# A change to a kernel

A Trainium2 kernel in raw Bass. Each change is traced through the code before it is run; then its result is given, and at the end why.

## The inputs

From the reference program:

~~~python
D_MODEL = 1024
BATCH = 1
SEQ = 256
DEPTH = 2
CHUNK = 64
EPS = 1e-6
POOL_WINDOWS = (2, 4, 8, 16)
POOL_GROUP = D_MODEL // 4
POOL_WIDTH = 4 * POOL_GROUP
SGU_LEN = 128
SGU_HEAD_DIM = 128
SGU_WIDTH = D_MODEL
SGU_HEADS = SGU_WIDTH // SGU_HEAD_DIM
GLA_HEADS = 4
GLA_KW = D_MODEL // 2
GLA_VW = D_MODEL
GLA_DK = GLA_KW // GLA_HEADS
GLA_DV = GLA_VW // GLA_HEADS
GLA_RANK = 16
GLA_TAU = 16.0
SB_HEAD_DIM = 128
SB_WIDTH = D_MODEL
SB_HEADS = SB_WIDTH // SB_HEAD_DIM
SB_QBLOCK = 128
EVEN_SIZES = (POOL_WIDTH, SGU_WIDTH, SGU_WIDTH, POOL_WIDTH + SGU_WIDTH)
ODD_SIZES = (GLA_KW, GLA_KW, GLA_VW, GLA_RANK, SB_WIDTH, SB_WIDTH, SB_WIDTH, GLA_VW + SB_WIDTH)
EVEN_IN = sum(EVEN_SIZES)
ODD_IN = sum(ODD_SIZES)
EVEN_MIX = POOL_WIDTH + SGU_WIDTH
ODD_MIX = GLA_VW + SB_WIDTH
N_EVEN = (DEPTH + 1) // 2
N_ODD = DEPTH // 2
DEPTH_2 = 1
HEAD_DIM = 64
ATTN_GROUPS = ((128, 1), (512, 4), (2048, 16))
N_GROUPS = len(ATTN_GROUPS)
ATTN_HEADS_PER_GROUP = 4
Q_BLOCK = 128
def setup_inputs(seed=0):
    out = dict(first_inputs(seed))
    for name, value in second_inputs(seed + 1).items():
        if name != "x":
            out[name + "_2"] = value
    return out
def setup_inputs(seed=0):
    import zlib
    import numpy as np
    out = dict(_drawn_inputs(seed))
    spreads = {}
    factors = {'pool_scale': 3.112,
     'sgu_norm_g': 7.547,
     'gla_gate_b': 7.145,
     'gla_norm_g': 6.054,
     'rwkv_k_k_2': 40.212,
     'rwkv_k_a_2': 3.747,
     'rwkv_ln_w_2': 4.226,
     'rwkv_ln_b_2': 4.034,
     'mix_post_norm_2': 4.131,
     'ffn_pre_norm_2': 12.21,
     'ffn_post_norm_2': 20.811,
     'ple_post_norm_2': 25.306}
    for name, (base, spread) in spreads.items():
        noise = np.random.default_rng([zlib.crc32(name.encode()), seed]).standard_normal(out[name].shape)
        drawn = base * np.exp(spread * noise) if base else spread * noise
        out[name] = __import__('jax').numpy.asarray(drawn.astype(out[name].dtype))
    for name, factor in factors.items():
        out[name] = (out[name] * factor).astype(out[name].dtype)
    return out
~~~

## The kernel

This version passes the check below. Parts that the changes do not touch are left out, as marked.

~~~python
from contextlib import ExitStack
import numpy as np
import concourse.bass as bass
from concourse import mybir
from concourse.alu_op_type import AluOpType as ALU
ACT = mybir.ActivationFunctionType
AX = mybir.AxisListType
F32 = mybir.dt.float32
F32R = mybir.dt.float32r
U32 = mybir.dt.uint32
P = 128
T = 256
D = 1024
KD = D // P
UNIT = 2048
CB = 256
# ... lines 17 to 28 stand in the diff
AT_G, AT_H, HD = 3, 4, 64
AT_W = AT_H * HD
AT_SPANS = ((128, 1), (512, 4), (2048, 16))
RW_H, RW_C, RW_B = 8, 128, 64
LEVELS = 5
# ... lines 34 to 36 left out
LOG_EXP, SIGMOID = "natural_log_exp_and_others", "sigmoid_and_others"
# ... lines 38 to 86 left out
CONST_PLACES = [layout([(k, constants()[k].shape[1]) for k in ph]) for ph in PHASES]
# ... lines 88 to 94 left out
WORK, SPARE = 58, 100
# ... lines 96 to 103 left out
E_ = dict(v=0, a=8, lev1=17, lev2=26, u=35, wraw=43, wt=47, bb=51, sq=0, h=35, vsq=35, sg=26, yt=30, z=34, inv=SPARE + 8)
O_ = dict(q=0, ki=4, sqq=8, skk=16, svv=24, sb=32, sg=40, yt=44, sq=8, h=16,
          k=SPARE, v=SPARE + 4, kt=SPARE + 12, t1=SPARE + 16, la=SPARE + 20, e=SPARE + 24, sqt=SPARE + 28,
          rs=SPARE + 30, glr=SPARE + 31, st=SPARE + 16, att=SPARE + 22)
def program(nc, ins, consts, out):
    x_in = ins["x"].rearrange("a (n p) d -> p (a n) d", p=P)
    out_t = out.rearrange("a (n p) d -> p (a n) d", p=P)
    units, jobs, schedule, ada_count = [], {}, [], [0]
    def unit(w, k0, nk, c0, nc_, ada=None):
        units.append(dict(src=w[k0 * P:(k0 + nk) * P, c0:c0 + nc_].rearrange("(k p) n -> p k n", p=P),
                          nk=nk, n=nc_, ada=ada, order=len(units), index=sum(u["ada"] is None for u in units)))
        return len(units) - 1
    def job(name, kind, i, layout_, unit_list, nk, x0, ready, col=0, k0=0, blocks=(P, P), x_of=None):
        steps = [(u, k0 + k, x_of[n * nk + k] if x_of else x0 + n * nk + k) for n, u in enumerate(unit_list) for k in range(nk)]
        jobs[name, i] = dict(order=len(jobs), kind=kind, i=i, layout=layout_, steps=steps, ready=ready, col=col,
                             blocks=blocks, name=name)
        schedule.append(("job", (name, i)))
# ... lines 121 to 123 left out
    def finish(name, i):
        schedule.append(("evacuate", (name, i)))
    def proj(name, kind, w, c0, n, x0, ready, layout_="F", kparts=1):
        for i in range(n):
            us = [unit(w, KD * kp, KD, c0 + i * CB, CB) for kp in range(kparts)]
            job(name, kind, i, layout_, us, KD, x0, ready)
    def step(name, i=None):
        schedule.append(("step", (name, i)))
    def ada(layer, part, i):
        c0 = part * D + i * CB
        schedule.append(("ada", unit(ins["ada_w"][layer], 0, KD, c0, CB, ada=(layer, c0 // P, ada_count[0]))))
        ada_count[0] += 1
    even_w, odd_w, w2nd = ins["even_in_w"][0], ins["odd_in_w"][0], ins["w_in_2"][0]
    HR = lambda n: (lambda xc: ("operand_ready", 8 * n + xc + 1))
# ... lines 138 to 159 stand in the diff
    for i in range(4):
        job("eu", "copy", i, "F", [unit(even_w, 0, KD, 1024 + i * CB, CB)], KD, 0, HR(0))
        step("windows", i)
    for i in range(4):
        step("sgu_z", i)
        job("egb", "gate", i, "F", [unit(even_w, 0, KD, 4096 + i * CB, CB)], KD, 0, HR(0))
    pool_u = unit(ins["pool_w"][0].rearrange("g c d -> (g c) d"), 0, 8, 0, CB)
    for g in range(4):
        job("pool", "pool", g, "F", [pool_u], 2, 8 + 2 * g, lambda xc: ("p_lo", 1), k0=2 * g)
        jobs["pool", g]["late"] = True
    even("ega", "gate", even_w, 3072)
    step("ada_gate")
    for i in range(4):
        us = [unit(ins["even_out_w"][0], KD * kp, KD, i * CB, CB) for kp in (1, 0)]
# ... lines 174 to 178 left out
    def odd(name, kind, c0, i, layout_="F", n=CB, blocks=(P, P)):
# ... lines 180 to 201 left out
    for n, (name, kind, c0, i) in enumerate(order):
# ... lines 203 to 217 left out
    def second(name, kind, c0, i, layout_="F", n=CB, blocks=(P, P)):
# ... lines 219 to 225 left out
    def ahead():
        name, kind, c0, i, lay = attn.pop(0)
# ... lines 228 to 231 left out
        jobs[name, i] = dict(order=len(jobs), kind=name, i=i, name=name, steps=[])
# ... lines 233 to 235 left out
        for _ in range(n):
# ... lines 237 to 314 left out
        for part in ("u", "t"):
# ... lines 316 to 412 left out
    with ctx:
        def sb(name, shape, dt=F32):
            return ctx.enter_context(nc.sbuf_tensor(name, shape, dt))
        sems = {}
        def S(name):
            if name not in sems:
                sems[name] = ctx.enter_context(nc.semaphore(name))
            return sems[name]
# ... lines 421 to 424 left out
        cst = sb("cst", [P, CONST_PLACES[0][1]])
# ... lines 426 to 428 left out
        ada_c = sb("ada_c", [P, 2, 24])
        mod = sb("mod", [P, 2, KD])
        silu_c = sb("silu_c", [P, KD])
# ... lines 432 to 435 left out
        h_hi = sb("h_hi", [P, KD, T], F32R)
# ... lines 437 to 441 left out
        PJ = [ctx.enter_context(nc.psum_tensor(f"pj{i}", [P, 512], F32)) for i in range(NBANK)]
        m_all = ctx.enter_context(nc.psum_tensor("m_all", [P, 4, 512], F32))
        M = [m_all[:, i, :] for i in range(4)]
# ... lines 445 to 448 left out
        def K(name):
            for ph, (places, _) in enumerate(CONST_PLACES):
                if name in places:
                    a, n = places[name]
                    return (cst, flat(E_["inv"], 4), cst_phase, cst_phase)[ph][:, a:a + n]
            raise KeyError(name)
        def vec(name, i=0, n=1):
            places, half = (ROWS_A, 0) if name in ROWS_A else (ROWS_B, 1)
            return cols[:, half, places[name][0] + i:places[name][0] + i + n]
        def bc(ap, n, at=1):
            shape = list(ap.shape)
            return ap.unsqueeze(at).broadcast_to(shape[:at] + [n] + shape[at:])
        def operand(part, xc):
            h, y = ((h_hi, y_hi), (h_lo, y_lo))[part]
            return h[:, xc, :] if xc < KD else y[:, xc - KD, :]
        def ring(u):
            return u if u < EARLY[0] else u - len(EARLY)
        def raw_of(u):
            if u in EARLY:
                return flat(8 + 8 * (u - EARLY[0]), 8)
            return raw[:, ring(u) % RAW, :]
        def unit_sem(u):
            return S(f"early_loaded{u}") if u in EARLY else S(f"unit_loaded{ring(u) % RAW}")
        def unit_loaded(eng, u):
            eng.wait_ge(unit_sem(u), 16 if u in EARLY else 16 * (ring(u) // RAW + 1))
        def evacuated(eng, key):
            n = jobs[key]["order"]
            eng.wait_ge(S(f"evacuated{n % NBANK}"), n // NBANK + 1)
        def projected(eng, key):
            eng.wait_ge(S("projected"), jobs[key]["projected"])
        def split_done(eng, i):
            eng.wait_ge(S(f"split{i % SPL}"), i // SPL + 1)
        def bank_of(key):
            return PJ[jobs[key]["order"] % NBANK]
        def done_reading(ins_, key):
            ins_.then_inc(S(f"evacuated{jobs[key]['order'] % NBANK}"), 1)
        for k in range(4):
            S(f"evacuated{k}")
# ... lines 487 to 506 left out
        ada_acc = (flat(55, 1), s0_flat)
# ... lines 508 to 515 left out
        one_less_mu = small[:, 46:60]
# ... lines 517 to 559 left out
        def normed_at(n):
            return ar((E_["h"], O_["h"], S_["h"], S_["h"], S_["h"])[n], 8)
# ... lines 562 to 570 left out
        def run(steps, job_part, split_to, part, ada_part=None):
# ... lines 572 to 595 left out
        def _(sp):
            sp.dma_start(c_rows, ins["c"].rearrange("a (n p) -> (a n) p", p=P)).then_inc(S("c_in"), 16)
            at_ring = {ring(u): u for u in range(len(units)) if u not in EARLY}
            for u, un in enumerate(units):
                if u not in EARLY and ring(u) >= RAW:
# ... lines 601 to 603 left out
                    else:
                        n = old["ada"][2]
                        if n in ADA_PE:
                            sp.wait_ge(S("ada_used"), n + 1)
                        else:
                            sp.wait_ge(S("ada_acc"), ADA_DVE.index(n) + 1)
# ... lines 610 to 613 left out
            def link(ins_):
                count[0] += 1
                ins_.then_inc(S(name), 1)
                eng.wait_ge(S(name), count[0])
            return link
        @block.gpsimd
        def _(pool):
            pool.memset(small_zero, 0.0).then_inc(S("scalars_set"), 1)
# ... lines 622 to 628 stand in the diff
        @block.scalar
        def _(act):
            link = chainer(act, "act_chain")
            act.dma_start(cst[:, :], consts[:, CONST_AT[0]:CONST_AT[1]]).then_inc(S("const_in"), 16)
            act.dma_start(ar(0, 8).rearrange("p (n c) t -> p n (c t)", n=2), x_in).then_inc(S("x_in"), 16)
            def load_all_rows():
                act.wait_ge(S("rows_zero"), 1)
                n = 0
                def load_rows(half, r, src):
                    act.dma_start(rows[r:r + src.shape[0], half, 0:src.shape[1]], src).then_inc(S("rows_loaded"), 16)
                for half, places in ((0, ROWS_A), (1, ROWS_B)):
                    for name, (r, nr) in places.items():
                        a = ins[name]
                        if name == "rwkv_mu_2":
                            load_rows(half, r, a[0:1, 0:1536].rearrange("a (n p) -> (a n) p", p=P))
                            load_rows(half, r + 12, a[0:1, 1536:1600])
                            load_rows(half, r + 13, a[0:1, 1600:1696])
                            n += 3
                            continue
                        if name == "gla_norm_g":
                            a = a.rearrange("a h (n p) -> (a h n) p", p=P)
                        elif name == "rwkv_r_k_2":
                            a = a.rearrange("a (b h) d -> (a b) (h d)", h=2)
                        elif len(a.shape) == 1:
                            a = a.rearrange("(n p) -> n p", p=P)
                        else:
                            a = a.rearrange("a (n p) -> (a n) p", p=P)
                        load_rows(half, r, a)
                        n += 1
                assert n == N_ROW_LOADS, n
            next_split = [0]
            def split_to(end):
                while next_split[0] < min(end, len(split_units)):
                    i = next_split[0]
                    next_split[0] += 1
                    u, n = split_units[i]["order"], split_units[i]["nk"] * split_units[i]["n"]
                    unit_loaded(act, u)
                    if i >= SPL:
                        act.wait_ge(S("projected"), split_units[i - SPL]["visited"])
                    nc.scalar.activation(w_hi[:, i % SPL, 0:n], raw_of(u)[:, 0:n], ACT.Copy).then_inc(S("split_hi"), 1)
            def squares(n, src, sq, wait, behind=None):
                for q in range(4):
                    wait(act, q)
                    nc.scalar.activation(ar(sq + 2 * q, 2), src[:, 2 * q:2 * q + 2, :], ACT.Square).then_inc(S("squares"), 1)
                if behind:
                    behind()
                act.wait_ge(S("sum_sq"), n + 1)
                link(nc.scalar.activation(rstd[:, :], M[0][:, 0:T], ACT.Ln, bias=eps_col, scale=1.0 / D))
                nc.scalar.activation(rstd[:, :], rstd[:, :], ACT.Exp, scale=-0.5).then_inc(S("rstd"), 1)
            def upper(n):
                for k in range(KD):
                    act.wait_ge(S("normed"), 8 * n + k + 1)
                    nc.scalar.activation(h_hi[:, k, :], normed_at(n)[:, k, :], ACT.Copy).then_inc(S("operand_hi"), 1)
            def load_x():
                act.wait_ge(S("c_turned"), 1)
                nc.scalar.activation(silu_c[:, :], PJ[0][:, 0:KD], ACT.Silu).then_inc(S("silu_c"), 1)
                for q in range(4):
                    act.wait_ge(S("x_turned"), q + 1)
                    nc.scalar.activation(x[:, 2 * q:2 * q + 2, :], M[q][:, :].rearrange("p (c t) -> p c t", c=2), ACT.Copy).then_inc(S("x_ready"), 1)
            def later_consts():
                act.wait_ge(S("x_ready"), 4)
                act.dma_start(w_raw, ins["sgu_w"][0].rearrange("h t s -> t h s")).then_inc(S("sgu_in"), 16)
                act.dma_start(b_all, ins["sgu_b"][0].rearrange("h t -> (h t)").partition_broadcast(P).rearrange("p (h t) -> p h t", h=8)).then_inc(S("sgu_in"), 16)
                act.dma_start(flat(E_["inv"], 4), consts[:, CONST_AT[1]:CONST_AT[2]]).then_inc(S("inv_in"), 16)
                act.dma_start(cst_phase[:, 0:CONST_PLACES[2][1]], consts[:, CONST_AT[2]:CONST_AT[3]]).then_inc(S("odd_const_in"), 16)
                act.dma_start(gate_w, ins["gla_gate_w"][0]).then_inc(S("gate_w_in"), 16)
            def params():
                act.wait_ge(S("params_turned"), 1)
# ... lines 697 to 709 stand in the diff
                act.wait_ge(S("sb_y"), SB_H)
                act.wait_ge(S("gla_states"), GLA_H)
                act.dma_start(cst_phase[:, 0:CONST_PLACES[3][1]], consts[:, CONST_AT[3]:CONST_AT[4]]).then_inc(S("late_in"), 16)
                act.dma_start(lora[0:32, 0, :], ins["rwkv_w2_2"][0]).then_inc(S("late_in"), 16)
                act.dma_start(lora[32:64, 0, :], ins["rwkv_a2_2"][0]).then_inc(S("late_in"), 16)
                act.dma_start(lora[0:96, 1, :], ins["rwkv_g2_2"][0]).then_inc(S("late_in"), 16)
                act.preload_act_table_set(LOG_EXP)
                squares(2, x, O_["sq"], lambda e, q: evacuated(e, ("oo", q)))
            def sgu_v():
                for tt in range(2):
                    for i in range(4):
                        evacuated(act, ("ev", i))
                    if tt == 1:
                        act.wait_ge(S("v_sq"), 1)
                    nc.scalar.activation(flat(E_["vsq"], 4), v_tok[:, tt, :], ACT.Square, accum_out=small[:, tt:tt + 1]).then_inc(S("v_sq"), 1)
                act.wait_ge(S("v_sq"), 2)
                link(nc.scalar.activation(small[:, 2:4], small[:, 0:2], ACT.Ln, bias=eps_col, scale=1.0 / D))
                nc.scalar.activation(small[:, 4:6], small[:, 2:4], ACT.Exp, scale=-0.5).then_inc(S("v_rstd"), 1)
            def windows(part):
# ... lines 729 to 731 left out
                nc.scalar.activation(y_hi[:, 0:8, :], lev[0][:, :, PAD:], ACT.Copy).then_inc(S("p_hi"), 1)
            def gla_z():
                for h in range(GLA_H):
                    act.wait_ge(S("gla_z"), h // 2 + 1)
                    nc.scalar.activation(ar(O_["la"] + h), M[h // 2][:, (h % 2) * T:(h % 2 + 1) * T].unsqueeze(1), ACT.Identity,
                                         bias=vec("gla_gate_b", h)).then_inc(S("gla_la"), 1)
# ... lines 738 to 740 left out
                nc.scalar.activation(flat(O_["t1"], 4), flat(O_["t1"], 4), ACT.Ln, bias=1.0).then_inc(S("gla_l1p"), 1)
            def gla_decay():
                act.wait_ge(S("gla_cum"), 1)
                nc.scalar.activation(flat(O_["e"], 4), flat(O_["la"], 4), ACT.Exp, scale=1 / GLA_TAU).then_inc(S("gla_exp"), 1)
                act.wait_ge(S("gla_t1_free"), 1)
                nc.scalar.activation(flat(O_["t1"], 4), flat(O_["la"], 4), ACT.Exp, scale=-1 / GLA_TAU).then_inc(S("gla_exp"), 1)
                act.wait_ge(S("gla_rest"), 1)
                nc.scalar.activation(flat(O_["t1"], 4), flat(O_["t1"], 4), ACT.Exp, scale=1 / GLA_TAU).then_inc(S("gla_exp"), 1)
            def gla_kt():
                for b in range(2):
                    act.wait_ge(S("gla_kt_turned"), b + 1)
                    nc.scalar.activation(flat(O_["kt"] + 2 * b, 2), M[b][:, :], ACT.Copy).then_inc(S("gla_kt"), 1)
            def gla_o(h):
                act.wait_ge(S("gla_o_done"), h + 1)
                nc.scalar.activation(GO(h), M[2][:, :].rearrange("p (c t) -> p c t", c=2), ACT.Copy).then_inc(S("gla_o"), 1)
# ... lines 756 to 758 left out
            def gla_n(h):
# ... lines 760 to 763 left out
                nc.scalar.activation(flat(O_["rs"], 1), flat(O_["rs"], 1), ACT.Exp, scale=-0.5).then_inc(S("gla_rs"), 1)
            def sb_z(h):
# ... lines 766 to 769 left out
                scale = float(P) ** -0.5
# ... lines 771 to 776 left out
            def sb_c(h):
# ... lines 778 to 781 left out
            def sb_o(h):
# ... lines 783 to 846 left out
            def gn_var():
# ... lines 848 to 852 left out
                nc.scalar.activation(flat(S_["grs2"], 4), flat(S_["grs2"], 4), ACT.Exp, scale=-0.5).then_inc(S("gn_rs"), 1)
            def gn_mean():
                nc.scalar.activation(xx[0:96, 1, :], xx[0:96, 1, :], ACT.Sigmoid).then_inc(S("gate_x"), 1)
            def at_s(n):
                act.wait_ge(S("at_max"), n + 1)
                nc.scalar.activation(sc(n), sc(n), ACT.Exp, bias=small[:, 20 + n:21 + n], accum_out=small[:, 28 + n:29 + n]).then_inc(S("at_exp"), 1)
            def at_t(n):
                act.wait_ge(S("at_turned"), n + 1)
                if n % 2 == 0:
                    nc.scalar.activation(pt(n)[:, 0:384], M[2][:, 0:384], ACT.Copy).then_inc(S("at_pt"), 2)
                else:
                    nc.scalar.activation(pt(n)[:, 0:512], M[2][:, :], ACT.Copy).then_inc(S("at_pt"), 1)
                    nc.scalar.activation(pt(n)[:, 512:768], M[3][:, 0:T], ACT.Copy).then_inc(S("at_pt"), 1)
            def at_o(n):
# ... lines 867 to 869 left out
                nc.scalar.activation(oa[half, h // 2, i * P:(i + 1) * P], M[1][half, T:T + P], ACT.Copy).then_inc(S("at_oa"), 1)
            def mixed(part):
                if part == 0:
# ... lines 873 to 875 left out
                    nc.scalar.activation(h_hi[:, 0:4, :], ar(S_["y"], 4), ACT.Copy).then_inc(S("mixed_hi"), 1)
                    return
                act.wait_ge(S("at_oa"), 2 * AT_H)
                nc.scalar.activation(h_hi[:, 4:6, :], oa, ACT.Copy).then_inc(S("mixed_hi"), 1)
            def root(name, bias=eps_col):
                act.wait_ge(S("sum_sq"), STATS[name][0] + 1)
                link(nc.scalar.activation(rstd[:, :], M[0][:, 0:T], ACT.Ln, bias=bias))
                nc.scalar.activation(rstd[:, :], rstd[:, :], ACT.Exp, scale=-0.5).then_inc(S("rstd"), 1)
            def ffn_pre():
                root("o")
                for k in range(KD):
                    act.wait_ge(S("x_update"), 8 + k + 1)
                    nc.scalar.activation(h_hi[:, k, :], x[:, k, :], ACT.Identity, bias=small_zero, scale=vec("ffn_pre_norm_2", k)).then_inc(S("operand_hi"), 1)
                for q in range(4):
                    nc.scalar.activation(ar(S_["sq"] + 2 * q, 2), x[:, 2 * q:2 * q + 2, :], ACT.Square).then_inc(S("squares"), 1)
            def ple_post():
                act.preload_act_table_set(LOG_EXP)
                root("e")
            def turn_p():
                act.preload_act_table_set(LOG_EXP)
                act.wait_ge(S("p_turned"), 1)
                nc.scalar.activation(flat(S_["p"], 2), M[1][:, :], ACT.Copy).then_inc(S("p_t"), 1)
                act.wait_ge(S("p_t"), 1)
                nc.scalar.activation(y_hi[:, 6:8, :], ar(S_["p"], 2), ACT.Copy).then_inc(S("p_hi"), 1)
            def split_p():
                projected(act, ("fi", 15))
                nc.scalar.activation(h_hi[:, 6:8, :], ar(S_["p"], 2), ACT.Copy).then_inc(S("p_hi"), 1)
            def ple_x():
                root("f", small_zero)
                for k in range(KD):
                    if k == 6:
                        projected(act, ("pe", 3))
                    act.wait_ge(S("x_update"), 16 + k + 1)
# ... lines 909 to 915 stand in the diff
                kind = j["kind"]
                if kind in ("copy", "copy_t", "copy16"):
                    projected(act, key)
                    if kind == "copy":
                        if key[0] == "ea":
                            act.wait_ge(S("pad_zero"), 3)
                            to = a_pad[:, 2 * i:2 * i + 2, PAD:]
                        else:
                            to = ar(dest[key[0]] + 2 * i, 2)
                        fr = b[:, :].rearrange("p (c t) -> p c t", c=2)
                    elif kind == "copy_t":
                        if key[0] == "av":
                            evacuated(act, ("bonus", 1))
                        to = flat(dest[key[0]], 6 if key[0] == "av" else 8).rearrange("p (n d) -> p n d", n=2)[:, :, i * CB:(i + 1) * CB]
                        fr = b[:, :].rearrange("p (c t) -> p c t", c=2)
                    else:
                        to, fr = flat(O_["glr"], 1)[0:16, :], b[0:16, 0:T]
# ... lines 933 to 937 left out
                two = b[:, :].rearrange("p (c t) -> p c t", c=2)
# ... lines 939 to 941 left out
                if kind in ("shifted", "wx"):
                    projected(act, key)
                    for rows_, fb, to, _, keep in shift_parts(*key):
                        nc.scalar.activation(to, b[rows_, fb * T:(fb + 1) * T], ACT.Identity, bias=small_zero[rows_], scale=keep).then_inc(S(f"kept_{key[0]}"), 1)
                if kind == "rope":
# ... lines 947 to 951 left out
                    for g in range(4):
                        to_ = slice(32 * g, 32 * g + 32)
                        fr_ = slice(32 * (g ^ 1), 32 * (g ^ 1) + 32)
                        nc.scalar.activation(sw_[to_, :], b[fr_, :], ACT.Copy).then_inc(S("swapped"), 1)
# ... lines 956 to 961 left out
                if kind == "up" and key[0] == "au":
                    act.wait_ge(S("merged"), i + 1)
                    nc.scalar.activation(y_hi[:, 8 + 2 * i:10 + 2 * i, :], ar(S_["m"] + 2 * i, 2), ACT.Copy).then_inc(S("merged_hi"), 1)
                if kind in ("out", "ffn0", "ple"):
                    projected(act, key)
                    if kind == "out":
                        nc.scalar.activation(ar(S_["osq"] + 2 * i, 2), two, ACT.Square).then_inc(S("squares"), 1)
# ... lines 969 to 999 left out
        def _(dve):
# ... lines 1001 to 1003 left out
            def modulation_part(u):
# ... lines 1005 to 1009 left out
                if n == 0:
                    dve.wait_ge(S("silu_c"), 1)
                if n >= 2:
                    dve.wait_ge(S("ada_used"), ADA_DVE[n - 2] + 1)
# ... lines 1014 to 1019 left out
                i_.then_inc(S("ada_acc"), 1)
# ... lines 1021 to 1023 left out
            def split_to(end):
                u_end = split_units[min(end, len(split_units)) - 1]["order"] + 1
                while next_split[0] < u_end:
                    split_next()
# ... lines 1028 to 1036 left out
            def lower(n, k):
                dve.wait_ge(S("operand_hi"), 8 * n + k + 1)
                V.tensor_tensor(h_lo[:, k, :], normed_at(n)[:, k, :], h_hi[:, k, :].bitcast(F32), ALU.subtract).then_inc(S("operand_ready"), 1)
            scaled = [0]
            before_upto = cst[:, CONST_PLACES[0][0]["before"][0]:CONST_PLACES[0][0]["before"][0] + 2 * P]
            def apply_norm(stat, n, src, dst, gain, shift=None):
                dve.wait_ge(S("rstd"), stat + 1)
                for k in range(KD + 3):
                    if k < KD:
                        V.scalar_tensor_tensor(out=dst[:, k, :], in0=src[:, k, :], scalar=gain(k), in1=rstd[:, :], op0=ALU.mult,
                                               op1=ALU.mult).then_inc(S("normed" if shift is None else "scaled"), 1)
                        scaled[0] += shift is not None
                    if shift is not None and 1 <= k <= KD:
                        dve.wait_ge(S("scaled"), scaled[0] - (k < KD))
                        V.tensor_scalar(dst[:, k - 1, :], dst[:, k - 1, :], shift(k - 1), None, ALU.add).then_inc(S("normed"), 1)
                    if k >= 3:
                        lower(n, k - 3)
# ... lines 1054 to 1093 stand in the diff
                dve.wait_ge(S("rstd"), 3)
                for k in range(KD):
                    V.scalar_tensor_tensor(out=x[:, k, :], in0=x[:, k, :], scalar=vec("final_g", k), in1=rstd[:, :], op0=ALU.mult, op1=ALU.mult).then_inc(S("x_update"), 1)
                dve.wait_ge(S("x_update"), 8)
            def sgu_w():
                dve.wait_ge(S("const_in"), 16)
                for b in range(2):
                    dve.wait_ge(S("sgu_w_turned"), b + 1)
                    V.tensor_tensor(w_t[:, 4 * b:4 * b + 4, :], M[1 + b][:, :].rearrange("p (h t) -> p h t", h=4), bc(K("upto"), 4), ALU.mult).then_inc(S("sgu_w"), 1)
            def sgu_v():
# ... lines 1104 to 1106 left out
            def windows(part):
# ... lines 1108 to 1111 left out
                for g, wd in ((0, 2),) if part == 0 else tuple(enumerate(WINDOWS))[1:] if part == 1 else ():
                    src, to = (lev[1 - g % 2] if g else a_pad), lev[g % 2]
# ... lines 1114 to 1128 left out
            def sgu_z(i):
                evacuated(dve, ("eu", i))
                dve.wait_ge(S("sgu_in"), 32)
                dve.wait_ge(S("sgu_z"), i + 1)
# ... lines 1133 to 1140 left out
            def gla_z():
# ... lines 1142 to 1144 left out
                for h in range(GLA_H):
                    V.tensor_tensor_scan(flat(O_["la"] + h, 1), K("gla_run"), flat(O_["t1"] + h, 1), 0.0, ALU.mult, ALU.add).then_inc(S("gla_cum_h"), 1)
# ... lines 1147 to 1149 left out
            def gla_decay():
# ... lines 1151 to 1163 left out
            def gla_att(h):
# ... lines 1165 to 1176 left out
            def gla_n(h):
# ... lines 1178 to 1185 left out
            def sb_z(h):
# ... lines 1187 to 1259 left out
            def key_unit():
# ... lines 1261 to 1263 left out
                ea = flat(S_["cs"], 4).rearrange("p (b c t) -> p b c t", b=4, c=2)
# ... lines 1265 to 1347 left out
            def mixed(part):
                dve.wait_ge(S("mixed_hi"), part + 1)
                a, b, src = ((0, 4, ar(S_["y"], 4)), (4, 6, oa))[part]
                V.tensor_tensor(h_lo[:, a:b, :], src, h_hi[:, a:b, :].bitcast(F32), ALU.subtract).then_inc(S("mixed_lo"), 1)
            def ffn_pre():
                def low(k):
                    dve.wait_ge(S("operand_hi"), 24 + k + 1)
# ... lines 1355 to 1364 left out
            def ple_x():
                def low(k):
                    dve.wait_ge(S("operand_hi"), 32 + k + 1)
                    V.tensor_tensor(h_lo[:, k, :], x[:, k, :], h_hi[:, k, :].bitcast(F32), ALU.subtract).then_inc(S("operand_ready"), 1)
                dve.wait_ge(S("rstd"), STATS["f"][0])
                add_normed(ar(S_["f"], 8), "ffn_post_norm_2", low)
            def turn_p():
                dve.wait_ge(S("p_hi"), 2)
                V.tensor_tensor(y_lo[:, 6:8, :], ar(S_["p"], 2), y_hi[:, 6:8, :].bitcast(F32), ALU.subtract).then_inc(S("p_lo"), 1)
            def split_p():
                dve.wait_ge(S("p_hi"), 3)
                V.tensor_tensor(h_lo[:, 6:8, :], ar(S_["p"], 2), h_hi[:, 6:8, :].bitcast(F32), ALU.subtract).then_inc(S("p_lo"), 1)
            def ple_post():
                dve.wait_ge(S("rstd"), STATS["e"][0])
                add_normed(ar(S_["e"], 8), "ple_post_norm_2")
            def sb_c(h):
                dve.wait_ge(S("sb_c_done"), h + 1)
                V.scalar_tensor_tensor(out=sbw(3), in0=M[1][:, 0:384], scalar=-1.0, in1=sbw(3), op0=ALU.mult, op1=ALU.add).then_inc(S("sb_arg"), 1)
# ... lines 1383 to 1389 stand in the diff
                kind = j["kind"]
                if kind == "rope":
                    n = ropes.index(key)
                    dve.wait_ge(S("swapped"), 4 * n + 4)
                    to = ar(S_["q" if key[0] == "aq" else "ak"] + 2 * i, 2)
                    sw_ = ar(S_["swap"], 2)
                    done_reading(V.tensor_tensor(to, b[:, :].rearrange("p (c t) -> p c t", c=2), bc(K("cos"), 2), ALU.mult), key)
                    link(V.tensor_tensor(sw_, sw_, bc(K("sin"), 2), ALU.mult))
                    evacuated(dve, key)
                    V.tensor_tensor(to, to, sw_, ALU.add).then_inc(S("roped"), 1)
                if kind == "up":
                    projected(dve, key)
                    two = b[:, :].rearrange("p (c t) -> p c t", c=2)
# ... lines 1403 to 1407 left out
                    else:
# ... lines 1409 to 1411 left out
                        V.tensor_tensor(mm, mm, ga, ALU.add).then_inc(S("merged"), 1)
# ... lines 1413 to 1481 left out
        def _(pe):
            def turn(to, src):
                n = src.shape[0]
                return nc.tensor.transpose(to, src, K("ident")[0:n, 0:n])
            def sum_squares(n, sq):
                for k in range(KD):
                    if k % 2 == 0:
                        pe.wait_ge(S("squares"), 4 * n + k // 2 + 1)
                    m = nc.tensor.matmul(M[0][:, 0:T], K("ones"), ar(sq + k)[:, 0, :], start=(k == 0), stop=(k == KD - 1))
                m.then_inc(S("sum_sq"), 1)
            def load_x():
# ... lines 1493 to 1498 stand in the diff
                    for c in range(2):
                        for tt in range(2):
                            m = turn(M[q][:, c * T + tt * P:c * T + (tt + 1) * P], xt[:, tt, (2 * q + c) * P:(2 * q + c + 1) * P])
                    m.then_inc(S("x_turned"), 1)
            def params():
                pe.wait_ge(S("rows_loaded"), 16 * N_ROW_LOADS)
                turn(PJ[1][:, 0:P], rows[:, 0, :])
                turn(PJ[1][:, P:2 * P], rows[:, 1, :]).then_inc(S("params_turned"), 1)
            def first_sum():
                sum_squares(0, E_["sq"])
            def norm(n):
                if n == 1:
                    sum_squares(1, O_["sq"])
            def final_norm():
                sum_squares(2, O_["sq"])
            def sgu_w():
# ... lines 1515 to 1519 left out
            def sgu_z(i):
                pe.wait_ge(S("v_normed"), 2)
                pe.wait_ge(S("sgu_w"), 2)
# ... lines 1523 to 1527 left out
                m.then_inc(S("sgu_z"), 1)
            def gla_z():
                pe.wait_ge(S("gate_w_in"), 16)
                evacuated(pe, ("glr", 0))
                for h in range(GLA_H):
                    m = nc.tensor.matmul(M[h // 2][:, (h % 2) * T:(h % 2 + 1) * T], gate_w[:, h * P:(h + 1) * P], flat(O_["glr"], 1)[0:16, :], start=True, stop=True)
                    if h % 2:
                        m.then_inc(S("gla_z"), 1)
            def gla_kt():
# ... lines 1537 to 1542 left out
            def gla_att(h):
                if h == 0:
                    pe.wait_ge(S("gla_kt"), 2)
# ... lines 1546 to 1556 left out
            def gla_o(h):
# ... lines 1558 to 1569 left out
            def gla_n(h):
# ... lines 1571 to 1574 left out
                    m = nc.tensor.matmul(M[3][:, 0:T], K("ones"), flat(O_["sqt"] + vh, 1), start=(vh == 0), stop=(vh == 1))
                m.then_inc(S("gla_ss"), 1)
            def sb_z(h):
# ... lines 1578 to 1606 left out
            def ple_post():
# ... lines 1608 to 1688 left out
            def rw_join():
                lower, upper_ = tiles
# ... lines 1691 to 1695 left out
            def rw_joined():
                lower, upper_ = tiles
# ... lines 1698 to 1718 left out
            def solve_u(c):
                pe.wait_ge(S("w0"), c + 1)
                pe.wait_ge(S("rw_cross"), 8)
                lower, upper_ = tiles
# ... lines 1723 to 1727 left out
            def rw_state():
# ... lines 1729 to 1731 left out
                for h, b, half, hs in heads:
                    hd = slice((2 * b + half) * HD, (2 * b + half + 1) * HD)
                    to = M[2][hs, b * HD:(b + 1) * HD]
# ... lines 1735 to 1737 left out
            def solve_y(c):
# ... lines 1739 to 1744 left out
                for h, b, half, hs in heads:
                    hd = slice((2 * b + half) * HD, (2 * b + half + 1) * HD)
                    to = M[3][hs, b * P:(b + 1) * P]
# ... lines 1748 to 1753 left out
            def run_mats(key):
# ... lines 1755 to 1762 left out
                for b in range(4) if n == 0 else (n - 2, n - 1):
                    for half in range(2):
                        hs, to = slice(HD * half, HD * (half + 1)), bank_of(both[half])
# ... lines 1766 to 1824 left out
            def turn_p():
# ... lines 1826 to 1830 left out
            def sb_c(h):
# ... lines 1832 to 1834 left out
                nc.tensor.matmul(M[1][:, 0:384], K("from_here"), sbw(2), start=True, stop=False, skip_group_check=True)
                nc.tensor.matmul(M[1][:, P:2 * P], K("ones"), sbw(2)[:, 2 * P:3 * P], start=False, stop=True, skip_group_check=True).then_inc(S("sb_c_done"), 1)
            def sb_o(h):
                pe.wait_ge(S("sb_w"), h + 1)
                evacuated(pe, ("sv", h // 2))
                if h == 0:
                    pe.wait_ge(S("gla_sq"), GLA_H)
                    pe.wait_ge(S("gla_o"), GLA_H)
                if h >= 1:
                    pe.wait_ge(S("sb_y"), h)
                nc.tensor.matmul(M[2][:, 0:T], sv_tok[:, 0, h * P:(h + 1) * P], sbw(4)[:, 0:T], start=True, stop=False, skip_group_check=True)
                nc.tensor.matmul(M[2][:, P:T], sv_tok[:, 1, h * P:(h + 1) * P], sbw(4)[:, T:T + P], start=False, stop=True, skip_group_check=True).then_inc(S("sb_o_done"), 1)
            steps = dict(mix_pre=mix_pre, mix_post=mix_post, ffn_stat=ffn_stat, ffn_post=ffn_post, ple_post=ple_post, lora_w=lora_w, lora_a=lora_a,
# ... lines 1848 to 1859 stand in the diff
                    unit_loaded(pe, u)
                    pe.wait_ge(S("silu_c"), 1)
                    w = raw_of(u).rearrange("p (k n) -> p k n", k=KD)
                else:
                    a = ADA_DVE.index(n)
# ... lines 1865 to 1875 stand in the diff
                if n >= NBANK:
                    pe.wait_ge(S(f"evacuated{n % NBANK}"), n // NBANK)
            def run_pair(keys):
                for k in range(KD):
                    for key in keys:
                        j = jobs[key]
                        b, un = bank_of(key), units[j["steps"][k][0]]
                        xc = j["steps"][k][2]
                        if k == 0:
                            bank_free(key)
                            split_done(pe, un["index"])
                        pe.wait_ge(S(j["ready"](xc)[0]), j["ready"](xc)[1])
                        wh, wl = (w[:, un["index"] % SPL, k * CB:(k + 1) * CB] for w in (w_hi, w_lo))
                        for fb in range(2):
                            cs, to = slice(fb * P, (fb + 1) * P), b[:, fb * T:(fb + 1) * T]
# ... lines 1891 to 1895 left out
            def run_job(key):
                j = jobs[key]
# ... lines 1898 to 1905 left out
                b = bank_of(key)
                blocks, steps_ = j["blocks"], j["steps"]
                together = len(set(blocks)) == 1
                order_ = [(s, fb) for s in range(len(steps_)) for fb in range(len(blocks))]
# ... lines 1910 to 1915 stand in the diff
                    if fb == 0:
                        pe.wait_ge(S(j["ready"](xc)[0]), j["ready"](xc)[1])
                    wh, wl = (w[:, un["index"] % SPL, k * un["n"]:(k + 1) * un["n"]] for w in (w_hi, w_lo))
                    xh, xl = operand(0, xc), operand(1, xc)
                    if j["layout"] == "F":
                        c = j["col"] + sum(blocks[:fb])
                        to, cs = b[0:width, fb * T:(fb + 1) * T], slice(c, c + width)
                        pairs = ((wh[:, cs], xh), (wh[:, cs], xl), (wl[:, cs], xh))
                    else:
                        ts = slice(fb * P, (fb + 1) * P)
                        cs = slice(j["col"], j["col"] + CB)
                        to = b[:, fb * CB:(fb + 1) * CB]
# ... lines 1928 to 1941 left out
def kernel(**inputs):
# ... lines 1943 to 1948 left out
    for name, a in inputs.items():
        a = _np.ascontiguousarray(a)
        arrays[f"in_{name}_dram"] = a
        ins[name] = nc.dram_tensor(f"in_{name}_dram", a.shape, _mybir.dt.from_np(a.dtype), kind="ExternalInput").ap()
# ... lines 1953 to 1960 left out
~~~

## The check

Each version is built for the chip and then run in the instruction-level simulator with its race detector on. The run must end, and the outputs must be finite and agree with the reference within bounds. A version can fail by a data race, a semaphore race, a deadlock, NaN or inf, wrong values, a read of memory that it has not written, or a refusal by the build. The simulator fills memory that was never written with NaN and refuses most reads of bytes that still belong to an earlier tile.

## Change 1, to the kernel above

~~~diff
--- before.py
+++ after.py
@@ -17,12 +17,13 @@
 RAW = 3
 EARLY = (3, 4, 5)
 SPL = 3
-ADA_BEHIND = {"ev": (0, 1, 2), "ea": (0, 1, 2), "ega": (1, 2, 3)}
+WIDE = 32
+ADA_BEHIND = {"ev": (1, 2, 3), "ea": (0, 1, 2), "ega": (1, 2, 3)}
 NBANK = 4
 EPS = 1e-6
 WINDOWS = (2, 4, 8, 16)
 PAD = max(WINDOWS)
-ADA_PE = (0, 3, 5)
+ADA_PE = (0, 3, 5, 6)
 ADA_DVE = [n for n in range(24) if n not in ADA_PE]
 GLA_H, GLA_C, GLA_TAU = 4, 64, 16.0
 SB_H = 8
@@ -138,22 +139,34 @@
     later_ada = [(0, 2, i) for i in range(4)] + [(1, part, i) for part in range(3) for i in range(4)]
     def even(name, kind, w, c0, layout_="F"):
         for i in range(4):
-            job(name, kind, i, layout_, [unit(w, 0, KD, c0 + i * CB, CB)], KD, 0, HR(0))
+            job(name, kind, i, layout_, [ev0_unit if (name, i) == ("ev", 0) else unit(w, 0, KD, c0 + i * CB, CB)], KD, 0, HR(0))
             if i in ADA_BEHIND[name]:
                 ada(*later_ada.pop(0))
     step("load_x")
-    for part in range(2):
-        for i in range(4):
-            ada(0, part, i)
-            if (part, i) == (0, 0):
-                step("first_sum")
-            if (part, i) == (1, 0):
-                step("first_scale")
-                step("params")
-    step("ada_first")
-    step("norm", 0)
+    ada(0, 0, 0)
+    ada(0, 1, 0)
+    ada(0, 0, 1)
+    step("first_sum")
+    ada(0, 1, 1)
+    ev0_unit = unit(even_w, 0, KD, 2048, CB)
+    step("first_split")
+    ada(0, 0, 2)
+    step("params")
+    step("first_scale")
+    for i in range(2):
+        step("ada_pair", i)
+    ada(0, 1, 2)
+    ada(0, 0, 3)
+    for i in range(2):
+        step("modulate", i)
+    last_pair_at = len(schedule)
+    ada(0, 1, 3)
+    for i in range(2, 4):
+        step("ada_pair", i)
+        step("modulate", i)
     step("later_consts")
     even("ev", "copy_t", even_w, 2048, "T")
+    jobs["ev", 0]["between"] = (6, schedule[last_pair_at][1])
     step("sgu_w")
     even("ea", "copy", even_w, 0)
     step("sgu_v")
@@ -622,7 +635,8 @@
             pool.memset(gn_eps_col, GN_EPS).then_inc(S("scalars_set"), 1)
             pool.memset(eps_col, EPS).then_inc(S("scalars_set"), 1)
             pool.memset(rows[:, :, :], 0.0).then_inc(S("rows_zero"), 1)
-            pool.wait_ge(S("ada_used"), EARLY[-1] + 1)
+            pool.wait_ge(S("ada_used"), 5)
+            split_done(pool, 0)
             pool.memset(a_pad[:, :, 0:PAD], 0.0).then_inc(S("pad_zero"), 1)
             pool.memset(lev[0][:, :, 0:PAD], 0.0).then_inc(S("pad_zero"), 1)
             pool.memset(lev[1][:, :, 0:PAD], 0.0).then_inc(S("pad_zero"), 1)
@@ -697,13 +711,19 @@
                 nc.scalar.activation(cols[:, :, :], PJ[1][:, 0:2 * P].rearrange("p (c t) -> p c t", c=2), ACT.Copy).then_inc(S("params"), 1)
             def first_sum():
                 act.preload_act_table_set(LOG_EXP)
-                squares(0, x, E_["sq"], lambda e, q: e.wait_ge(S("x_ready"), q + 1), load_all_rows)
+                squares(0, x, E_["sq"], lambda e, q: e.wait_ge(S("x_ready"), q + 1), lambda: (load_all_rows(), split_to(1)))
+            def modulate(i):
+                act.wait_ge(S("x_scaled"), 1)
+                act.wait_ge(S("modulation"), i + 1)
+                for k in (2 * i, 2 * i + 1):
+                    nc.scalar.activation(normed_at(0)[:, k, :], normed_at(0)[:, k, :], ACT.Identity, bias=ada_c[:, 0, k:k + 1],
+                                         scale=mod[:, 0, k:k + 1]).then_inc(S("normed"), 1)
+                for k in (2 * i, 2 * i + 1):
+                    act.wait_ge(S("normed"), k + 1)
+                    nc.scalar.activation(h_hi[:, k, :], normed_at(0)[:, k, :], ACT.Copy).then_inc(S("operand_hi"), 1)
             def norm(n):
-                if n == 0:
-                    split_to(1)
-                else:
-                    act.preload_act_table_set(LOG_EXP)
-                    squares(1, x, O_["sq"], lambda e, q: evacuated(e, ("eo", q)))
+                act.preload_act_table_set(LOG_EXP)
+                squares(1, x, O_["sq"], lambda e, q: evacuated(e, ("eo", q)))
                 upper(n)
             def final_norm():
                 act.wait_ge(S("sb_arg"), SB_H)
@@ -909,7 +929,7 @@
                     nc.scalar.activation(h_hi[:, k, :], x[:, k, :], ACT.Copy).then_inc(S("operand_hi"), 1)
             steps = dict(mix_pre=mix_pre, shift=shift, lora_w=lora_w, lora_a=lora_a, decay_exp=decay_exp, decay_rest=decay_rest, key_sq=key_sq, key_norms=key_norms, rw_cross=rw_cross, rw_join=rw_join, rw_joined=rw_joined, solve_w=solve_w, solve_u=solve_u, solve_y=solve_y,
                          gn_mean=gn_mean, gn_sq=gn_sq, gn_var=gn_var, at_s=at_s, at_t=at_t, at_o=at_o, mixed=mixed, ffn_pre=ffn_pre,
-                         turn_p=turn_p, split_p=split_p, ple_x=ple_x, ple_post=ple_post, load_x=load_x, first_sum=first_sum, params=params, later_consts=later_consts, norm=norm, final_norm=final_norm, sgu_v=sgu_v, windows=windows, gla_z=gla_z, gla_decay=gla_decay, gla_kt=gla_kt, gla_o=gla_o, gla_n=gla_n, sb_z=sb_z, sb_c=sb_c, sb_o=sb_o)
+                         turn_p=turn_p, split_p=split_p, ple_x=ple_x, ple_post=ple_post, load_x=load_x, first_sum=first_sum, params=params, modulate=modulate, later_consts=later_consts, norm=norm, final_norm=final_norm, sgu_v=sgu_v, windows=windows, gla_z=gla_z, gla_decay=gla_decay, gla_kt=gla_kt, gla_o=gla_o, gla_n=gla_n, sb_z=sb_z, sb_c=sb_c, sb_o=sb_o)
             def evac(key):
                 j = jobs[key]
                 i, b = j["i"], bank_of(key)
@@ -1054,40 +1074,38 @@
             def modulation(layer):
                 return V.scalar_tensor_tensor(out=mod[:, layer, :], in0=ada_c[:, layer, 8:16], scalar=1.0,
                                               in1=vec("norm_g", 8 * layer, 8), op0=ALU.add, op1=ALU.mult)
-            def ada_first():
+            def first_split():
                 split_to(1)
-                dve.wait_ge(S("params"), 1)
-                dve.wait_ge(S("ada_used"), 8)
-                V.tensor_tensor(ada_c[:, 0, 0:16], M[3][:, 0:16], vec("ada_b", 0, 16), ALU.add).then_inc(S("ada_read"), 1)
-                dve.wait_ge(S("ada_read"), 1)
-                link(modulation(0))
-                link(V.tensor_scalar(one_less_mu, vec("rwkv_mu_2", 0, 14), -1.0, 1.0, ALU.mult, ALU.add))
+            def ada_pair(i):
+                if i == 0:
+                    dve.wait_ge(S("params"), 1)
+                    link(V.tensor_scalar(one_less_mu, vec("rwkv_mu_2", 0, 14), -1.0, 1.0, ALU.mult, ALU.add))
+                dve.wait_ge(S("ada_used"), 2 * i + 2)
+                two = lambda ap: ap.rearrange("p (s c) -> p s c", s=2)[:, :, 2 * i:2 * i + 2]
+                sums = PJ[2][:, 128 * i:128 * i + 128].rearrange("p (s c w) -> p s c w", s=2, c=2)[:, :, :, 0]
+                link(V.tensor_tensor(two(ada_c[:, 0, 0:16]), sums, two(vec("ada_b", 0, 16)), ALU.add))
+                V.scalar_tensor_tensor(out=mod[:, 0, 2 * i:2 * i + 2], in0=ada_c[:, 0, 8 + 2 * i:10 + 2 * i], scalar=1.0,
+                                       in1=vec("norm_g", 2 * i, 2), op0=ALU.add, op1=ALU.mult).then_inc(S("modulation"), 1)
+            def modulate(i):
+                for k in (2 * i, 2 * i + 1):
+                    lower(0, k)
             def ada_gate():
                 dve.wait_ge(S("ada_used"), 17)
                 V.tensor_tensor(ada_c[:, 0, 16:24], M[3][:, 16:24], vec("ada_b", 16, 8), ALU.add).then_inc(S("ada_read"), 1)
-                dve.wait_ge(S("ada_read"), 2)
+                dve.wait_ge(S("ada_read"), 1)
             def ada_rest():
                 dve.wait_ge(S("ada_used"), 20)
                 V.tensor_tensor(ada_c[:, 1, 0:16], M[3][:, 24:40], vec("ada_b", 24, 16), ALU.add).then_inc(S("ada_read"), 1)
-                dve.wait_ge(S("ada_read"), 3)
+                dve.wait_ge(S("ada_read"), 2)
                 link(modulation(1))
             def ada_last():
                 dve.wait_ge(S("ada_used"), 24)
                 V.tensor_tensor(ada_c[:, 1, 16:24], M[3][:, 40:48], vec("ada_b", 40, 8), ALU.add).then_inc(S("ada_read"), 1)
-                dve.wait_ge(S("ada_read"), 4)
+                dve.wait_ge(S("ada_read"), 3)
             def first_scale():
                 dve.wait_ge(S("rstd"), 1)
                 V.tensor_tensor(normed_at(0), x[:, :, :], bc(rstd[:, :], KD), ALU.mult).then_inc(S("x_scaled"), 1)
             def norm(n):
-                if n == 0:
-                    dve.wait_ge(S("x_scaled"), 1)
-                    h0 = normed_at(0)
-                    for k in range(KD + 3):
-                        if k < KD:
-                            V.tensor_scalar(h0[:, k, :], h0[:, k, :], mod[:, 0, k:k + 1], ada_c[:, 0, k:k + 1], ALU.mult, ALU.add).then_inc(S("normed"), 1)
-                        if k >= 3:
-                            lower(0, k - 3)
-                    return
                 apply_norm(n, n, x[:, :, :], normed_at(n), lambda k: mod[:, n, k:k + 1], lambda k: ada_c[:, n, k:k + 1])
             def final_norm():
                 projected(dve, ("oo", 3))
@@ -1383,7 +1401,7 @@
             steps = dict(mix_pre=mix_pre, shift=shift, decays=decays, key_sq=key_sq, key_norms=key_norms, key_kt=key_kt, key_unit=key_unit, rk=rk, rw_inputs=rw_inputs,
                          rw_blocks=rw_blocks, rw_u=rw_u, rw_t=rw_t, rw_state=rw_state, gn_mean=gn_mean, gn_var=gn_var, rw_gate=rw_gate,
                          at_s=at_s, mixed=mixed, ffn_pre=ffn_pre, ffn_fold=ffn_fold, ffn_eps=sq_eps, turn_p=turn_p, split_p=split_p, ple_x=ple_x,
-                         ple_post=ple_post, ada_first=ada_first, ada_gate=ada_gate, ada_rest=ada_rest, ada_last=ada_last, first_scale=first_scale, norm=norm, final_norm=final_norm, sgu_w=sgu_w, sgu_v=sgu_v, windows=windows, sgu_z=sgu_z, gla_z=gla_z, gla_decay=gla_decay, gla_att=gla_att, gla_n=gla_n, sb_z=sb_z, sb_c=sb_c)
+                         ple_post=ple_post, ada_pair=ada_pair, modulate=modulate, first_split=first_split, ada_gate=ada_gate, ada_rest=ada_rest, ada_last=ada_last, first_scale=first_scale, norm=norm, final_norm=final_norm, sgu_w=sgu_w, sgu_v=sgu_v, windows=windows, sgu_z=sgu_z, gla_z=gla_z, gla_decay=gla_decay, gla_att=gla_att, gla_n=gla_n, sb_z=sb_z, sb_c=sb_c)
             def evac(key):
                 j = jobs[key]
                 i, b = j["i"], bank_of(key)
@@ -1493,6 +1511,8 @@
                 pe.wait_ge(S("const_in"), 16)
                 pe.wait_ge(S("c_in"), 16)
                 turn(PJ[0][:, 0:KD], c_rows).then_inc(S("c_turned"), 1)
+                for _ in range(9):
+                    nc.tensor.matmul(M[1][:, 0:T], K("ones"), cst[:, 0:T], start=True, stop=True)
                 pe.wait_ge(S("x_in"), 16)
                 xt = ar(0, 8).rearrange("p (n c) t -> p n (c t)", n=2)
                 for q in range(4):
@@ -1848,12 +1868,14 @@
                          key_norms=key_norms, rw_cross=rw_cross, rw_blocks=rw_blocks, rw_join=rw_join, rw_joined=rw_joined, rw_state=rw_state, rw_u=rw_u, rw_t=rw_t,
                          solve_w=solve_w, solve_u=solve_u, solve_y=solve_y, gn_mean=gn_mean, gn_var=gn_var, rw_gate=rw_gate, at_s=at_s, at_t=at_t, at_o=at_o, turn_p=turn_p,
                          load_x=load_x, first_sum=first_sum, params=params, norm=norm, final_norm=final_norm, sgu_w=sgu_w, sgu_z=sgu_z, gla_z=gla_z, gla_kt=gla_kt, gla_att=gla_att, gla_o=gla_o, gla_n=gla_n, sb_z=sb_z, sb_c=sb_c, sb_o=sb_o)
-            def ada_unit(u):
+            def ada_unit(u, here=False):
+                if u == jobs["ev", 0]["between"][1] and not here:
+                    return
                 layer, blk, n = units[u]["ada"]
                 if n == 0:
                     pe.wait_ge(S("x_ready"), 4)
-                if n in (8, 17, 20):
-                    pe.wait_ge(S("ada_read"), 1 + (8, 17, 20).index(n))
+                if n in (17, 20):
+                    pe.wait_ge(S("ada_read"), 1 + (17, 20).index(n))
                 if n == 20:
                     pe.wait_ge(S("gla_rs"), GLA_H)
                 if n in ADA_PE:
@@ -1865,11 +1887,13 @@
                     pe.wait_ge(S("ada_acc"), a + 1)
                 for fb in range(2):
                     to = M[3][:, 24 * layer + blk + fb:24 * layer + blk + fb + 1]
+                    if n < 8:
+                        to = PJ[2][:, (2 * n + fb) * WIDE:(2 * n + fb + 1) * WIDE]
                     if n in ADA_PE:
                         for k in range(KD):
-                            m = nc.tensor.matmul(to, w[:, k, fb * P:(fb + 1) * P], silu_c[:, k:k + 1], start=(k == 0), stop=(k == KD - 1))
+                            m = nc.tensor.matmul(to, w[:, k, fb * P:(fb + 1) * P], silu_c[:, k:k + 1].broadcast_to([P, WIDE]), start=(k == 0), stop=(k == KD - 1))
                     else:
-                        m = nc.tensor.matmul(to, ada_acc[a % 2][:, fb * P:(fb + 1) * P], K("ones")[:, 0:1], start=True, stop=True)
+                        m = nc.tensor.matmul(to, ada_acc[a % 2][:, fb * P:(fb + 1) * P], K("ones")[:, 0:WIDE if n < 8 else 1], start=True, stop=True)
                 m.then_inc(S("ada_used"), 1)
             def bank_free(key):
                 n = jobs[key]["order"]
@@ -1910,6 +1934,8 @@
                 if not together:
                     order_.sort(key=lambda sf: (sf[1], sf[0]))
                 for at, (s, fb) in enumerate(order_):
+                    if "between" in j and (s, fb) == (j["between"][0], 0):
+                        ada_unit(j["between"][1], here=True)
                     (u, k, xc), un, width = steps_[s], units[steps_[s][0]], blocks[fb]
                     if fb == 0 and (s == 0 or steps_[s - 1][0] != u):
                         split_done(pe, un["index"])
~~~

### Trace

1. The diff, hunk by hunk.
 - Constants: `WIDE = 32`; `ADA_BEHIND["ev"]` becomes (1, 2, 3); `ADA_PE` gains 6, so `ADA_DVE` becomes 1, 2, 4, 7, 8, ...
 - Schedule: layer-0 shift and scale units are interleaved, `ev0_unit` is created early, steps `first_split`, `ada_pair`, `modulate` are new, and the unit for n=7 is handed to job ("ev", 0) through `between`.
 - Pool: waits become `ada_used` 5 and split 0.
 - ACT: `split_to(1)` moves behind the squares; `modulate` writes arena 35..42 and `h_hi`, with `normed` and `operand_hi`.
 - DVE: `ada_first` and the n=0 branch of `norm` go; `ada_pair` reads PJ[2] and writes `ada_c` and `mod`; the `ada_read` values drop by one.
 - PE: nine extra matmuls into M[1]; for n<8 the sums go to PJ[2]; the wait at n=8 goes; `between` is served in `run_job`.

2. Numbering. The ada calls give n=0 (shift, pair 0), 1 (scale, 0), 2 (shift, 1), 3 (scale, 1), 4 (shift, 2), 5 (scale, 2), 6 (shift, 3), 7 (scale, 3). Units are 0, 1, 2, 3 for n=0..3, 4 for `ev0_unit`, then 5, 6, 7, 8 for n=4..7. `EARLY` units 3, 4, 5 are therefore n=3, the weight of ev 0, and n=4, at flat(8), flat(16) and flat(24).

3. Do the pool memsets overwrite early units still being read? They touch a_pad (8), lev1 (17) and lev2 (26). `ada_used` 5 covers n=0..4, hence units 3 and 5; n=4 passes through `ada_acc`, so DVE has read unit 5. `split_done(pool, 0)` covers unit 4, index 0 among the non-ada units. DVE's part of the split subtracts ACT's upper half, whose lines are left out. On the printed lines this closes.

4. Index check on the sums. n writes columns (2n+fb)*32: n=0 at 0 and 32, n=1 at 64 and 96, n=7 at 448 and 480, ending at 512, exactly one 2 KiB bank. `ada_pair(i)` views columns 128i..128i+127 as (s, c, w) with w=0: s=0 is n=2i, s=1 is n=2i+1. The destination `two(...)` takes entries 2i, 2i+1 of shift and of scale. For i=3: columns 384, 416, 448, 480 go to ada_c 6, 7, 14, 15. Values are right. There is one PSUM input, in fp32, which is legal on VectorE.

5. Is `mod` the same formula? (scale+1)*norm_g, with `link` between the two instructions; `params` is waited for at i=0. ACT then computes scale*x + bias on the array that `first_scale` made, after `x_scaled` 1 and `modulation` i+1. `normed` now gets counts 1..8 from ACT and 9 onward from DVE in `norm(1)`. DVE had waited on `operand_hi` 8, which follows those, so the two sources are ordered.

6. Does `between` deadlock? Pair 3 needs `ada_used` 8. PE runs ev 0 steps 0..5, needing `operand_ready` 6, which comes from `modulate(2)` after pair 2, which needs `ada_used` 6 (n=0..5). Before step 6, PE runs n=7, waiting for `ada_acc` 4. DVE traces that part after `modulate(1)` and before pair 2; its own wait is `ada_used` ADA_DVE[1]+1 = 3. Then pair 3 proceeds and step 6 gets its operand. No cycle.

7. The later `ada_read` counts: by `ada_gate`, nine ada units follow the first eight, so `ada_used` 17 is met. n=17 waits for 1, n=20 for 2, matching the renumbered increments. Closed.

8. Nine matmuls into M[1] read `cst` after `const_in`; M[1] is then overwritten by the x transposes on the same engine, and MATMULs complete in program order per the Trainium skill's TensorE page. Moving operand width 256 lies within `cst`, since it holds several 128-column constants. Closed.

9. Can ev 2, order 2 and hence in PJ[2], overwrite sums unread? It follows ev 0, whose last step waits for `operand_ready` 8, after pair 3. Closed.

10. Who else uses PJ[2] while DVE reads it? Pair 0 waits for `params`, whose transposes on PE come after n=4. So PE has finished n=0..4 when pair 0 reads columns 0..127 and pair 1 reads 128..255. The next PE instructions in PJ[2] are n=5 and n=6, both in `ADA_PE`. Their waits are `unit_loaded(pe, u)` and `silu_c` 1 only. Does loading order them? Unit 6 has ring index 3 and reuses the slot of unit 0 (n=0, an `ada_used` wait); unit 7 reuses that of unit 1 (an `ada_acc` wait). Neither depends on `modulation`, or on anything after pair 0. The removed test at n=8 offered nothing here, and none replaced it.

11. So matmuls of n=5 (columns 320..383) and n=6 (384..447) run unordered with DVE reads of columns 0..255 of one bank, all partitions. Bytes are disjoint, but the PSUM page of the Trainium skill states that a TensorE write with a VectorE access to the same bank and quadrant collides even at disjoint columns. Pair 2, waiting for `ada_used` 6, likewise meets n=6, which can still be running. n=7 is safe against pair 2 by step 6.

12. Does the surrounding code guard this elsewhere? `ada_gate` reads columns 16..23 but waits for 17, not 12, and PE blocks at n=17 until the read: the bank is quiet during that read although the columns differ. `ada_pair` for i=0, 1, 2 has no such quiet point. The overlap in time depends on when unit 6 arrives relative to `params`, so actual coincidence is schedule-dependent, while the missing order is certain.

13. Forecast: values, shapes, slots and deadlock all close. The one open fault is the PSUM bank conflict on PJ[2] between PE's n=5/6 and DVE's pairs 0..2. It is expected to be reported as a race; the remaining doubt is whether disjoint columns that need not coincide in time are reported.

Verdict before the run: it fails with a data race (chance of passing: 38 in 100).

### Result

The version failed with a data race.

~~~text
PsumBankConflict: PSUM bank conflict (core 0): DVE READ(pj2) and the earlier PE WRITE(pj2) both use PSUM bank 2, partitions 0-31, and nothing orders them: the earlier instruction is PE instruction #86 and engine DVE is only synchronized with PE instructions through #74.
Prior Instruction I-3569 :  PE Matmult out=[dt.float32@pj2_set+352:[[512, 128], [1, 32]]] in=[dt.float32@silu_c_set+3:[[8, 128], [0, 32]], dt.float32@raw_set+896:[[6144, 128], [1, 128]]] start_tensor_calc=False stop_tensor_calc=False tile_size=(128, 128) tile_position=(0, 0) 
Current Instruction I-1780 : DVE TensorTensor wait:S[ada_used]>=2 out=[dt.float32@ada_c_set:[[48, 128], [8, 2], [1, 2]]] in=[dt.float32@pj2_set:[[512, 128], [32, 4]], dt.float32@cols_set:[[256, 128], [8, 2], [1, 2]]] op=AluOpType.add  update:S[dve_chain]++1
~~~

## Trying a fix

Steps 10 and 11 found this: PE #86, writing `pj2` at +352, is n=5, fb=1, k=3; pair 0 on DVE is ordered only through #74, the last `params` transpose. PE must hold n=5 until pair 1 has read, and pair 2 must wait for n=6.

~~~diff
--- before.py
+++ after.py
@@ -1081,5 +1081,5 @@
                     dve.wait_ge(S("params"), 1)
                     link(V.tensor_scalar(one_less_mu, vec("rwkv_mu_2", 0, 14), -1.0, 1.0, ALU.mult, ALU.add))
-                dve.wait_ge(S("ada_used"), 2 * i + 2)
+                dve.wait_ge(S("ada_used"), (2, 4, 7, 8)[i])
                 two = lambda ap: ap.rearrange("p (s c) -> p s c", s=2)[:, :, 2 * i:2 * i + 2]
                 sums = PJ[2][:, 128 * i:128 * i + 128].rearrange("p (s c w) -> p s c w", s=2, c=2)[:, :, :, 0]
@@ -1875,4 +1875,6 @@
                 if n == 0:
                     pe.wait_ge(S("x_ready"), 4)
+                if n == 5:
+                    pe.wait_ge(S("modulation"), 2)
                 if n in (17, 20):
                     pe.wait_ge(S("ada_read"), 1 + (17, 20).index(n))
~~~

`modulation` 2 follows both early reads and needs only n=0 to 3, `params` and the first scale, so PE's wait at n=5 closes no cycle. Pair 2 now waits for `ada_used` 7, and n=7 comes after `operand_ready` 6, hence after pair 2; pair 3 waits for 8. Bank 2 is then quiet during every read. The remaining risk is a second fault behind this one, likely in lines left out around the early split or the pool memsets. Chance of passing: 84 in 100.

The patched version passed the check.

The run confirms that the two waits satisfy the check; it was not run on a chip, and neither wait was tested alone. The patch cures the fault and gives up n=5 and n=6 under pairs 0 and 1, and n=6 under pair 2. "PE must hold n=5" is too strong: by the code, pairs 0 and 1 could wait for `ada_used` 7 instead, which was not run. "needs only n=0 to 3" is false: `params` follows n=4 on PE.

## Why change 1 failed

The deciding rule is from the Trainium skill's PSUM page: two engines may not use one bank and quadrant together, disjoint columns included. The kernel before had DVE wait for `ada_used` 8 and PE's n=8 wait for `ada_read` 1.

On a chip, accesses that coincide raise `PSUM_COLLISION` and mostly give the reader wrong data, by the same page; whether they coincide was not run.

The trace in hindsight. The forecast before the first run was right, and steps 10 and 11 decided it. Step 3 rests in part on left-out split lines, and step 6's placing of DVE's n=7 work on the left-out driver. The result settles step 13's doubt: an unordered pair at disjoint columns is reported. The second hazard of step 11, n=6 against pair 2, is closed in the patched version by pair 2's wait for `ada_used` 7; n=7 already came after pair 2.

To carry over. When one late read of a PSUM bank is split into several early reads, check that each read is ordered against every access of another engine to that bank and quadrant, in flight or still to come, whichever columns it uses.
